# A change to a kernel

A Trainium2 kernel in Tile for eight cores. Each change is traced through the code before it is run; then its result is given, and at the end why.

## The inputs

From the reference program:

~~~python
D_MODEL = 2048
BATCH = 1
SEQ = 256
DEPTH = 2
GRID_W = 64
CTX_LEN = 256
N_BRANCH = 4
BRANCH_W = 512
HEAD_DIM = 64
NA_HEADS = BRANCH_W // HEAD_DIM
NA_WIN_ROWS = 8
NA_WIN_COLS = 16
POOL_SIZES = (2, 4, 8, 16)
POOL_GROUP = BRANCH_W // len(POOL_SIZES)
GQA_Q_HEADS = BRANCH_W // HEAD_DIM
GQA_KV_HEADS = 2
Q_BLOCK = 128
ROPE_THETA = 10000.0
CONV_WIDTH = 31
EPS = 1e-6
PROJ_PARTS = (
    ("a_k", BRANCH_W), ("a_v", BRANCH_W),
    ("c_k", GQA_KV_HEADS * HEAD_DIM), ("c_v", GQA_KV_HEADS * HEAD_DIM),
    ("a_q", BRANCH_W), ("c_q", BRANCH_W),
    ("a_gate", BRANCH_W), ("b_in", BRANCH_W), ("b_gate", BRANCH_W),
    ("c_gate", BRANCH_W), ("d_glu", 2 * BRANCH_W), ("d_gate", BRANCH_W),
    ("merge", N_BRANCH * D_MODEL),
)
KV_COLS = 2 * BRANCH_W + 2 * GQA_KV_HEADS * HEAD_DIM
IN_COLS = sum(w for _, w in PROJ_PARTS)
kernel_name = "hybrid_parallel_gated_diffusion_block"
_drawn_inputs = setup_float32
def setup_float32(seed: int = 0) -> dict:
    key = jax.random.key(0)
    ks = jax.random.split(key, 24)
    f = jnp.float32
    nrm = lambda k, shape, s: jax.random.normal(k, shape, f) * s
    return {
        "x": nrm(ks[0], (BATCH, SEQ, D_MODEL), 1.0),
        "c": nrm(ks[1], (BATCH, D_MODEL), 1.0),
        "ctx": nrm(ks[2], (BATCH, CTX_LEN, D_MODEL), 1.0),
        "c_ctx": nrm(ks[3], (D_MODEL,), 1.0),
        "w_ada": nrm(ks[4], (DEPTH, D_MODEL, 3 * D_MODEL), D_MODEL ** -0.5),
        "b_ada": nrm(ks[5], (DEPTH, 3 * D_MODEL), 0.01),
        "g_pre": 1.0 + nrm(ks[6], (DEPTH, D_MODEL), 0.05),
        "g_post": 1.0 + nrm(ks[7], (DEPTH, D_MODEL), 0.05),
        "w_in": nrm(ks[8], (DEPTH, D_MODEL, IN_COLS), D_MODEL ** -0.5),
        "na_rpb": nrm(ks[9], (DEPTH, NA_HEADS, 2 * NA_WIN_ROWS - 1, 2 * NA_WIN_COLS - 1), 0.1),
        "pool_w": nrm(ks[10], (DEPTH, len(POOL_SIZES), POOL_GROUP, POOL_GROUP), POOL_GROUP ** -0.5),
        "pool_scale": 1.0 + nrm(ks[11], (DEPTH, BRANCH_W), 0.1),
        "q_norm": 1.0 + nrm(ks[12], (DEPTH, HEAD_DIM), 0.05),
        "k_norm": 1.0 + nrm(ks[13], (DEPTH, HEAD_DIM), 0.05),
        "conv_w": nrm(ks[14], (DEPTH, CONV_WIDTH, BRANCH_W), CONV_WIDTH ** -0.5),
        "conv_b": nrm(ks[15], (DEPTH, BRANCH_W), 0.01),
        "conv_ln_g": 1.0 + nrm(ks[16], (DEPTH, BRANCH_W), 0.05),
        "conv_ln_b": nrm(ks[17], (DEPTH, BRANCH_W), 0.01),
        "conv_pw": nrm(ks[18], (DEPTH, BRANCH_W, BRANCH_W), BRANCH_W ** -0.5),
        "w_branch": nrm(ks[19], (DEPTH, N_BRANCH, BRANCH_W, D_MODEL), BRANCH_W ** -0.5),
        "w_out": nrm(ks[20], (DEPTH, D_MODEL, D_MODEL), D_MODEL ** -0.5),
    }
def setup_float32(seed=0):
    import zlib
    import numpy as np
    out = dict(_drawn_inputs(seed))
    spreads = {}
    factors = {'b_ada': 3.121,
     'na_rpb': 8.0,
     'q_norm': 8.0,
     'k_norm': 8.0,
     'conv_b': 8.0,
     'conv_ln_g': 2.957,
     'conv_ln_b': 8.0}
    for name, (base, spread) in spreads.items():
        noise = np.random.default_rng([zlib.crc32(name.encode()), seed]).standard_normal(out[name].shape)
        drawn = base * np.exp(spread * noise) if base else spread * noise
        out[name] = __import__('jax').numpy.asarray(drawn.astype(out[name].dtype))
    for name, factor in factors.items():
        out[name] = (out[name] * factor).astype(out[name].dtype)
    return out
def setup_inputs():
    return {k: jnp.asarray(v).astype(jnp.bfloat16) for k, v in setup_float32(0).items()}
~~~

## The kernel

This version passes the check below. Parts that the changes do not touch are left out, as marked.

~~~python
import sys
import numpy as np
import ml_dtypes
from concourse import mybir
import concourse.bass as bass
BF = mybir.dt.bfloat16
F32 = mybir.dt.float32
I32 = mybir.dt.int32
AF = mybir.ActivationFunctionType
OP = mybir.AluOpType
AX = mybir.AxisListType
EPS = 1e-6
GRID = 64
def input_shard_spec():
    return {}
def _consts():
    p = np.arange(128)
    cb = np.zeros((128, 384), np.float32)
    cb[:, 0:128] = np.eye(128)
    cb[:, 128:256] = (p[:, None] // 64 == p[None, :] // 64) / 512.0
    cb[:, 256:384] = np.eye(128) + np.roll(np.eye(128), 64, axis=1)
    cf = np.zeros((128, 512), np.float32)
# ... lines 23 to 26 left out
    C = np.zeros((256, 64), np.float32)
    S = np.zeros((256, 64), np.float32)
# ... lines 29 to 51 left out
def kernel(tc, ins, outs):
    nc = tc.nc
    V, A, G, T = nc.vector, nc.scalar, nc.gpsimd, nc.tensor
# ... lines 55 to 68 left out
    GRP = [list(range(8))]
# ... lines 70 to 73 left out
    ade = nc.dram_tensor("ade", [8, 2048], F32)
    brow = nc.dram_tensor("brow", [2, 7, 64 * 127], BF)
    from contextlib import ExitStack
    with ExitStack() as st:
        P1 = st.enter_context(tc.sbuf_pool(name="p1", bufs=1))
        PB = st.enter_context(tc.sbuf_pool(name="pb", bufs=3))
        P2 = st.enter_context(tc.sbuf_pool(name="p2", bufs=2))
        PJ = st.enter_context(tc.psum_pool(name="pj", bufs=2))
        SY = st.enter_context(tc.psum_pool(name="sy", bufs=2))
        TP = st.enter_context(tc.psum_pool(name="tp", bufs=1))
        MS = st.enter_context(tc.psum_pool(name="ms", bufs=1))
        MG = st.enter_context(tc.psum_pool(name="mg", bufs=2))
        def ps(pool, shape, dt=F32):
            fr = sys._getframe(1)
            nm = fr.f_code.co_name + "".join(str(fr.f_locals.get(k, "")) for k in ("l", "s", "which"))
            return pool.tile(shape, dt, name="ps_" + nm, tag="t_" + pool.name)
        def ld(dst, src, eng=None):
            return (eng or sy).dma_start(out=dst, in_=src)
        def mm(o, l, r, first, last):
            T.matmul(o, lhsT=l, rhs=r, start=first, stop=last)
        identf = P1.tile([128, 128], F32, name="identf")
        cbt = P1.tile([128, 384], BF, name="cbt_s")
        ld(cbt[:], cb_d[:, :], nc.scalar)
        cft = P1.tile([128, 512], F32, name="cft_s")
        ident = cbt[:, 0:128]
        blkln = cbt[:, 128:256]
        rt = []
        for l in range(2):
            r = P1.tile([128, 128], BF, name=f"rt{l}")
            G.memset(r[:], 0.0)
            rt.append(r)
        wfill = P1.tile([128, 512], BF, name="wfill", tag="jk")
        V.memset(wfill[:], 0.0)
        rc = P1.tile([128, 128], BF, name="rc")
        G.memset(rc[:], 0.0)
        rc2 = P1.tile([128, 128], BF, name="rc2")
        nh_ = P1.tile([128, 4], F32, name="nh")
# ... lines 111 to 114 left out
        ld(rc[16:32, :], c_ctx[:].rearrange("(k p) -> k p", p=128), ae)
        def ldrow(r, nm, l, of, eng=None):
            off = o256 if eng is None else a256
            ld(rc[r:r + 2, :] if r < 40 else rc2[r:r + 2, :],
               ins[nm][l, ds(off + of, 256)].rearrange("(k p) -> k p", p=128), eng)
# ... lines 120 to 123 left out
        xts = [P1.tile([128, 2, 2048], BF, name=f"xt{s}", tag=("wb", "GA")[s]) for s in range(2)]
        xt = lambda i: xts[i // 2][:, i % 2, :]
        w_ada = ins["w_ada"]
        st.enter_context(tc.manual_schedule(engines={mybir.EngineType.SP}))
        man = st.enter_context(ExitStack())
        man.enter_context(tc.manual_schedule(engines={mybir.EngineType.SP, mybir.EngineType.PE}))
        def load_ada(l, of, nm, tag, nk=4):
            wa = P1.tile([128, 16, 256], BF, name=nm, tag=tag)
            for k0 in range(0, 16, nk):
                ld(wa[:, k0:k0 + nk, :],
                   w_ada[l, k0 * 128:(k0 + nk) * 128, ds(o256 + of, 256)].rearrange("(k p) c -> p k c", p=128))
            return wa
# ... lines 136 to 140 left out
        def wslice(l, off, n):
            return w_in[l, :, ds(off, n)].rearrange("(k p) c -> p k c", p=128)
        GSPEC = {
# ... lines 144 to 153 left out
        def loadw(l, g, gate=None):
            n, parts = GSPEC[g]
            w = P1.tile([128, 16, n], BF, name=f"w_{g}{l}", tag=f"w_{g}")
            if gate is not None:
                V.tensor_copy(w[0:1, 0, 0:1], gate)
            for c0, off, wd in parts:
                nk = {64: 8, 128: 8, 256: 4}[wd]
                for k0 in range(0, 16, nk):
                    ld(w[:, k0:k0 + nk, c0:c0 + wd],
                       w_in[l, k0 * 128:(k0 + nk) * 128, ds(off(), wd)].rearrange("(k p) c -> p k c", p=128))
            return w
        W = {}
# ... lines 166 to 168 left out
        L = [dict(), dict()]
        def load_small(l):
            d = L[l]
            two = lambda a, n: a.unsqueeze(1).broadcast_to([n, 2, 64])
            row = lambda a, b: rt[l][a:b, :].rearrange("r (h p) -> r h p", h=2)
            ld(row(48, 63), ins["conv_w"][l, 0:30, ds(o64, 64)].rearrange("(j s) c -> j s c", s=2))
            ld(rt[l][63:64, 0:64], ins["conv_w"][l, 30:31, ds(o64, 64)])
            ld(row(64, 72), two(ins["conv_ln_g"][l, :].rearrange("(r p) -> r p", p=64), 8))
            ld(row(72, 80), two(ins["conv_ln_b"][l, :].rearrange("(r p) -> r p", p=64), 8))
            ld(row(80, 81), two(ins["conv_b"][l:l + 1, ds(o64, 64)], 1))
            ld(row(81, 82), two(ins["pool_scale"][l:l + 1, ds(o64, 64)], 1))
        def load_small2(l):
            d = L[l]
            d["pw"] = pw = P1.tile([128, 8, 64], BF, name=f"pw{l}", tag="pw")
            d["plw"] = plw = P1.tile([128, 128], BF, name=f"plw{l}", tag="plw")
            d["gn"] = gn = P1.tile([128, 2, 64], BF, name=f"gn{l}", tag="gn")
            ld(gn[:, 0, :], ins["k_norm"][l:l + 1, :].broadcast_to([128, 64]))
            ld(gn[:, 1, :], ins["q_norm"][l:l + 1, :].broadcast_to([128, 64]))
            ld(plw[:].rearrange("p (h c) -> p h c", h=2),
               ins["pool_w"][l].rearrange("g k c -> (g k) c")[ds(ogr, 128), ds(ohalf, 64)].unsqueeze(1).broadcast_to([128, 2, 64]))
            for hh in range(2):
                ld(pw[hh * 64:hh * 64 + 64, :, :], ins["conv_pw"][l, :, ds(o64, 64)].rearrange("(r p) c -> p r c", p=64))
        def load_rpb(l, step, eng):
            d = L[l]
            if step == 0:
                d["lr"] = lr = P1.tile([64, 7, 127], BF, name=f"lr{l}", tag="lsq")
# ... lines 195 to 198 left out
            else:
                d["bt"] = bt = P1.tile([128, 8, 64], BF, name=f"bt{l}", tag="bt")
# ... lines 201 to 203 left out
        def prep_small(l, need_c):
            d = L[l]
            tp = ps(TP, [128, 128], BF)
            T.transpose(tp[:], rt[l][:], ident)
            ct = P1.tile([128, 128], F32, name=f"ct{l}")
            d["ct"] = ct
            V.tensor_copy(ct[:, 48:96], tp[:, 48:96])
            D2 = P1.tile([128, 16, 128], BF, name=f"D2{l}", tag="D2")
            for eng, a, b in ((V, 0, 10), (G, 10, 16)):
                eng.tensor_tensor(out=D2[:, a:b], in0=cbt[:, 256:384].unsqueeze(1).broadcast_to([128, b - a, 128]),
                                  in1=ct[:, 48 + a:48 + b].unsqueeze(2).broadcast_to([128, b - a, 128]), op=OP.mult)
            d["D2"] = D2
        def prep_small2(l):
            d = L[l]
            bias = P1.tile([128, 2, 4, 64], BF, name=f"bias{l}", tag="bias")
            for qt in range(2):
                V.tensor_tensor(out=bias[:, qt], in0=d["bt"][:, 3 - 2 * qt:7 - 2 * qt, :],
                                in1=cft[:, 384:448].unsqueeze(1).broadcast_to([128, 4, 64]), op=OP.add)
            d["bias"] = bias
            gn = P1.tile([128, 2, 64], F32, name=f"gnf{l}", tag="gnf")
            V.tensor_copy(gn[:, 0, :], d["gn"][:, 0, :])
            V.tensor_scalar(out=gn[:, 1, :], in0=d["gn"][:, 1, :], scalar1=0.125, scalar2=None, op0=OP.mult)
            Cg = P1.tile([128, 2, 2, 64], F32, name=f"Cg{l}", tag="Cg")
            Sg = P1.tile([128, 2, 2, 64], F32, name=f"Sg{l}", tag="Sg")
            V.tensor_tensor(out=Cg[:], in0=cft[:, 128:256].rearrange("p (t d) -> p t d", t=2).unsqueeze(2).broadcast_to([128, 2, 2, 64]),
                            in1=gn[:].unsqueeze(1).broadcast_to([128, 2, 2, 64]), op=OP.mult)
            gr = gn[:].rearrange("p k (a h i) -> p (k a) h i", a=2, h=2)
            sc = cft[:, 256:384].rearrange("p (t a h i) -> p t a h i", t=2, a=2, h=2)
            for tt in range(2):
                for k in range(2):
                    for h in range(2):
                        V.tensor_tensor(
                            out=Sg[:, tt, k, :].rearrange("p (a h i) -> p a h i", a=2, h=2)[:, :, h, :],
                            in0=sc[:, tt, :, h, :],
                            in1=gn[:, k, :].rearrange("p (a h i) -> p a h i", a=2, h=2)[:, :, 1 - h, :], op=OP.mult)
            d.update(gnf=gn, Cg=Cg, Sg=Sg)
        def loadb(l):
            wb = P1.tile([128, 2, 8, 256], BF, name=f"wb{l}", tag="wb")
            for pr, lo, hi in ((0, 0, 1), (1, 3, 2)):
                for hh, br in ((0, lo), (1, hi)):
                    for r0 in (0, 4):
                        ld(wb[hh * 64:hh * 64 + 64, pr, r0:r0 + 4],
                           ins["w_branch"][l, br, r0 * 64:r0 * 64 + 256, ds(o256, 256)].rearrange("(r p) c -> p r c", p=64))
            return wb
        def loado(l):
            wo = P1.tile([128, 2, 2048], BF, name=f"wo{l}", tag="wo")
            for k in range(2):
                for q in range(4):
                    ld(wo[:, k, q * 512:(q + 1) * 512], ins["w_out"][l, ds(o256 + 128 * k, 128), q * 512:(q + 1) * 512])
            return wo
        AB = P1.tile([128, 8, 8], F32, name="AB")
        CV = {}
        for key in ((0, 0), (0, 1)):
            CV[key] = P1.tile([128, 8, 128], BF, name="cv%d%d" % key, tag="cv%d" % key[1])
        big = lambda nm: PB.tile([128, 8, 512], BF, name=nm, tag="big")
        OG, ZA, HX = {}, {}, {}
        OG[0, 0], OG[0, 1], ZA[0, 0] = big("og00"), big("og01"), big("za00")
        tp = ps(TP, [128, 128], BF)
        T.transpose(tp[:], rc[:], ident)
        c0 = P1.tile([128, 40], F32, name="c0")
        V.tensor_copy(c0[:], tp[:, 0:40])
        th0 = P1.tile([128, 32], F32, name="th0")
# ... lines 266 to 268 left out
        scv = P1.tile([128, 16, 4], BF, name="scv")
        thk = th0[:].rearrange("p (v k) -> p k v", v=2)
        V.tensor_copy(scv[:, :, 0:2], thk)
        V.tensor_tensor(out=scv[:, :, 2:4], in0=thk, in1=scv[:, :, 0:2], op=OP.subtract)
        V.tensor_scalar(out=c0[:, 36:38], in0=c0[:, 36:38], scalar1=1.0, scalar2=None, op0=OP.add)
        xT = [P1.tile([128, 16, 256], BF, name=f"xT{s}", tag=f"xT{s}") for s in range(2)]
        rs = P1.tile([128, 4], F32, name="rs0")
        def prenorm(i):
            ss = P1.tile([128, 1], F32, name=f"ss{i}")
            junk = P1.tile([128, 2048], BF, name="junk", tag="mg%d" % (i % 2))
            if i % 2 == 0:
                A.activation(out=junk[:], in_=xt(i), func=AF.Square, accum_out=ss[:])
            else:
                V.scalar_tensor_tensor(out=junk[:], in0=xt(i), scalar=1.0, in1=xt(i),
                                       op0=OP.mult, op1=OP.mult, accum_out=ss[:])
            V.tensor_scalar(out=ss[:], in0=ss[:], scalar1=1.0 / 2048, scalar2=EPS, op0=OP.mult, op1=OP.add)
            G.tensor_tensor(out=rs[:, i:i + 1], in0=ss[:], in1=nhalf, op=OP.pow)
            V.tensor_scalar(out=xt(i), in0=xt(i), scalar1=rs[:, i:i + 1], scalar2=None, op0=OP.mult)
            for h in range(2):
                tq = ps(PJ, [128, 8, 128], BF)
                for j in range(8):
                    T.transpose(tq[:, j, :], xt(i)[:, (h * 8 + j) * 128:(h * 8 + j + 1) * 128], ident)
                o = xT[i // 2][:, h * 8:(h + 1) * 8, (i % 2) * 128:(i % 2) * 128 + 128]
                if h == 0:
                    V.tensor_copy(o, tq[:])
                else:
                    A.copy(o, tq[:])
        def adamm_mm(pa, was, j0, j1):
            for j in range(j0, j1):
                for kt in range(16):
                    mm(pa[:, j, :], was[j // 2][:, kt, (j % 2) * 128:(j % 2) * 128 + 128], scv[:, kt, :], kt == 0, kt == 15)
        def warm(n):
            p = ps(SY, [128, 512])
            for _ in range(n):
                mm(p[:], ident, wfill[:], True, True)
        def adamm_ev(pa, n):
            r = P1.tile([128, n, 2, 2], F32, name=f"ar{n}", tag="ar")
            V.tensor_copy(r[:], pa[:].rearrange("p j (a v) -> p j a v", a=2))
            V.tensor_tensor(out=r[:, :, 0], in0=r[:, :, 0], in1=r[:, :, 1], op=OP.add)
            return r
        def adamm(was, n):
            pa = ps(MG, [128, n, 4])
            adamm_mm(pa, was, 0, n)
            return adamm_ev(pa, n)
        pa_ps = ps(MG, [128, 4, 4])
        adamm_mm(pa_ps, wa0, 0, 2)
        prenorm(0)
# ... lines 316 to 318 left out
        abl = P1.tile([128, 2, 2, 2], F32, name="abl")
        for t in range(2):
            V.tensor_scalar(out=abl[:, t, 0, :], in0=pa[:, 2 + t, 0, :], scalar1=c0[:, 36 + t:37 + t],
                            scalar2=c0[:, 32 + t:33 + t], op0=OP.add, op1=OP.mult)
            V.tensor_scalar(out=abl[:, t, 1, :], in0=pa[:, t, 0, :], scalar1=c0[:, 34 + t:35 + t],
                            scalar2=None, op0=OP.add)
        col = st.enter_context(ExitStack())
        ccx = {}
        nsem = [0]
        def open_col(shared):
            col.close()
            ccx["cc"] = col.enter_context(tc.collective(replica_groups=GRP, shared_outs=shared, sems=len(shared) + 4))
            nsem[0] = 0
        open_col([AB[:], ade[:, :], CV[0, 0][:], CV[0, 1][:], OG[0, 0][:], OG[0, 1][:], ZA[0, 0][:]])
        def xchg(dst, src, pat, a2a=False):
            cc = ccx["cc"]
            s_ = cc.sems[nsem[0]]
            nsem[0] += 1
            kw = dict(rearrange=pat) if a2a else dict(repeat=pat)
            inc = cc.remote_dma_broadcast_einops(dst, src, remote_sem=s_, **kw)
            cc.wait_inc(s_, inc, acquire=[dst])
        xchg(AB[:], abl[:].rearrange("p a b c -> p (a b c)"), "R p f -> S p R f")
# ... lines 341 to 344 left out
        load_rpb(0, 0, sy)
        W[0, "qk"] = loadw(0, "qk")
        load_small(0)
        W[0, "tm"] = loadw(0, "tm")
# ... lines 349 to 353 left out
        PM = P1.tile([128, 2, 256], BF, name="PM")
        ld(PM[:], pm_d[:, :].rearrange("(g t) s -> g t s", t=256)[ds(pid // 2, 1)].rearrange("g (t p) s -> p (g t) s", p=128))
        G.memset(rc2[:], 0.0)
        for k, (l, of) in enumerate(ada2):
# ... lines 358 to 360 left out
        def modulate(s):
            lastv = lasta = lastg = None
            for kt in range(16):
                r, t = kt // 2, kt % 2
# ... lines 365 to 369 left out
                elif kt % 4 == 3:
                    lasta = A.activation(out=o, in_=o, func=AF.Identity, scale=a_, bias=b_)
                else:
                    lastv = V.tensor_scalar(out=o, in0=o, scalar1=a_, scalar2=b_, op0=OP.mult, op1=OP.add)
            return lastv, lasta, lastg
        def rhsT(l, s):
            if l == 0:
                return lambda kt: xT[s][:, kt, :]
            h = HX[s][:].rearrange("p S (k t) -> p S k t", k=16)
            return lambda kt: h[:, :, kt, :]
        def lhsTok(l, s):
            if l == 0:
                return lambda kt, tt: xT[s][:, kt, tt * 128:tt * 128 + 128]
            hc = st_(l, s).get("hc") or copy_hc(s)[0]
            return lambda kt, tt: hc[:, kt, tt * 128:tt * 128 + 128]
        def copy_hc(s):
            hc = P1.tile([128, 16, 256], BF, name=f"hc{s}", tag="wa")
            src = lambda tt: HX[s][:, tt * 4:tt * 4 + 4, :].rearrange("p S (k t) -> p S k t", k=16)
            dst = lambda tt: hc[:, :, tt * 128:tt * 128 + 128].rearrange("p k (S t) -> p S k t", S=4)
            a = V.tensor_copy(dst(0), src(0))
            b = A.copy(dst(1), src(1))
            st_(1, s)["hc"] = hc
            return hc, a, b
        def projT(l, s, o, w, c0_):
            f = rhsT(l, s)
            oo = o if l == 0 else o.rearrange("p (a b) -> p a b", b=32)
            for kt in range(16):
                last = T.matmul(oo, lhsT=w[:, kt, c0_:c0_ + 128], rhs=f(kt), start=kt == 0, stop=kt == 15)
            return last
        S = {}
        def st_(l, s):
            return S.setdefault((l, s), {})
        def layer_tiles(l):
            d = L[l]
            d["KT"] = P1.tile([128, 512], BF, name=f"KT{l}", tag="KT")
            G.memset(d["KT"][64:128, :], 0.0)
            d["KC"] = P1.tile([128, 512], BF, name=f"KC{l}", tag="KC")
            d["VU"] = P1.tile([128, 4, 256], BF, name=f"VU{l}", tag="VU")
            for s in range(2 if l == 0 else 1):
                aq = P1.tile([128, 256], BF, name=f"aq{l}{s}", tag=f"aq{s}")
                cq = P1.tile([128, 2, 256], BF, name=f"cq{l}{s}", tag=f"cq{s}")
                G.memset(aq[64:128, :], 0.0)
                U = P1.tile([128, 288], BF, name=f"U{l}{s}", tag=f"U{s}")
                G.memset(U[:], 0.0)
                st_(l, s).update(aq=aq, cq=cq, U=U)
        def do_glu(l, s, part=None):
            if part in (None, 0):
                st_(l, s)["glup"] = ps(PJ, [128, 256])
                last = projT(l, s, st_(l, s)["glup"][:], W[l, "glu"], 0)
            if part == 0:
                return last
            p = st_(l, s)["glup"]
            U = st_(l, s)["U"]
            th = P1.tile([64, 256], F32, name="gth", tag="sq")
            A.activation(out=th[:], in_=p[64:128, :], func=AF.Tanh, scale=0.5)
            V.scalar_tensor_tensor(out=U[0:64, 15:271], in0=th[:], scalar=1.0, in1=p[0:64, :],
                                   op0=OP.add, op1=OP.mult)
            V.tensor_copy(U[64:128, 14:270], U[0:64, 15:271])
        def do_qk(l, s, kv_only=False):
            p = ps(PJ, [128, 256])
            projT(l, s, p[:], W[l, "qk"], 0)
            if not kv_only:
                V.tensor_scalar(out=st_(l, s)["aq"][0:64, :], in0=p[0:64, :], scalar1=0.125, scalar2=None, op0=OP.mult)
            V.tensor_copy(L[l]["KT"][0:64, s * 256:(s + 1) * 256], p[64:128, :])
        def do_tm(l, s, kv_only=False):
            d = L[l]
            f = lhsTok(l, s)
            n = 256 if kv_only else 384
            qk = P1.tile([128, 2, 128], F32, name="qk", tag="qk")
            for tt in range(2):
                p = ps(PJ, [128, 384])
                for kt in range(16):
                    last = T.matmul(p[:, 0:n], lhsT=f(kt, tt), rhs=W[l, "tm"][:, kt, 0:n], start=kt == 0, stop=kt == 15)
                A.copy(qk[:, tt, :], p[:, 0:128])
                A.copy(d["VU"][:, s * 2 + tt, 0:n - 128], p[:, 128:n])
            sq = P1.tile([128, 4, 64], F32, name="sq", tag="sq")
            q4 = qk[:].rearrange("p t (k d) -> p (t k) d", k=2)
            G.tensor_tensor(out=sq[:], in0=q4, in1=q4, op=OP.mult)
            ms = P2.tile([128, 4], F32, name="qms", tag="qms")
            V.tensor_reduce(out=ms[:], in_=sq[:], axis=AX.X, op=OP.add)
            V.tensor_scalar(out=ms[:], in0=ms[:], scalar1=1.0 / 64, scalar2=EPS, op0=OP.mult, op1=OP.add)
            rr = P2.tile([128, 4], F32, name="qrr", tag="qrr")
            G.tensor_tensor(out=rr[:], in0=ms[:], in1=nh_[:], op=OP.pow)
            r1 = P1.tile([128, 4, 64], F32, name="r1", tag="r1")
            if s == 0:
                V.tensor_tensor(out=r1[:], in0=q4, in1=d["Cg"][:].rearrange("p t k d -> p (t k) d"), op=OP.mult)
                r2 = P1.tile([128, 4, 64], F32, name="r2", tag="r2")
                v8 = lambda a: a.rearrange("p t (a h i) -> p (t a) h i", a=2, h=2)
                for h in range(2):
                    V.tensor_tensor(out=v8(r2[:])[:, :, h, :], in0=v8(q4)[:, :, 1 - h, :],
                                    in1=v8(d["Sg"][:].rearrange("p t k d -> p (t k) d"))[:, :, h, :], op=OP.mult)
                V.tensor_tensor(out=r1[:], in0=r1[:], in1=r2[:], op=OP.add)
            else:
                V.tensor_tensor(out=r1[:].rearrange("p (t k) d -> p t k d", t=2),
                                in0=q4.rearrange("p (t k) d -> p t k d", t=2),
                                in1=d["gnf"][:].unsqueeze(1).broadcast_to([128, 2, 2, 64]), op=OP.mult)
            V.tensor_tensor(out=r1[:], in0=r1[:], in1=rr[:].unsqueeze(2).broadcast_to([128, 4, 64]), op=OP.mult)
            r1v = r1[:].rearrange("p (t k) d -> p t k d", t=2)
            q6 = P2.tile([128, 2, 6, 64], BF, name="q6", tag="q6")
            qb = r1v[:, :, 1:2, :].broadcast_to([128, 2, 2, 64])
            A.copy(q6[:, :, 0, :], r1v[:, :, 0, :])
            G.tensor_tensor(out=q6[:, :, 1, :], in0=r1v[:, :, 0, :], in1=q6[:, :, 0, :], op=OP.subtract)
            if not kv_only:
                V.tensor_copy(q6[:, :, 2:4, :], qb)
                V.tensor_tensor(out=q6[:, :, 4:6, :], in0=qb, in1=q6[:, :, 2:4, :], op=OP.subtract)
            tq = ps(TP, [128, 3, 256], BF)
            ne = 1 if kv_only else 3
            for e_ in range(ne):
                for tt in range(2):
                    T.transpose(tq[:, e_, tt * 128:(tt + 1) * 128], q6[:, tt, 2 * e_:2 * e_ + 2, :].rearrange("p k d -> p (k d)"), ident)
            V.tensor_copy(d["KC"][:, s * 256:(s + 1) * 256], tq[:, 0, :])
            if not kv_only:
                A.copy(st_(l, s)["cq"][:], tq[:, 1:3, :])
            return last
        def do_gates(l, s):
            p = ps(PJ, [128, 2, 256])
            for i in range(2):
                projT(l, s, p[:, i, :], W[l, "g"], i * 128)
            th = P1.tile([128, 2, 256], BF, name="sgt", tag="r2")
            A.activation(out=th[:], in_=p[:], func=AF.Tanh, scale=0.5)
            sg = P1.tile([128, 2, 256], BF, name=f"sg{l}{s}", tag=f"sg{s}")
            V.scalar_tensor_tensor(out=sg[:], in0=th[:], scalar=1.0, in1=p[:], op0=OP.add, op1=OP.mult)
            st_(l, s)["sg"] = sg
            st_(l, s)["og"] = P1.tile([128, 2, 256], BF, name=f"ogl{l}{s}", tag=f"ogl{s}")
        def do_conv(l, s):
            d, e = L[l], st_(l, s)
            p = ps(SY, [128, 256])
            for j in range(16):
                mm(p[:], d["D2"][:, j, :], e["U"][:, 2 * j:2 * j + 256], j == 0, j == 15)
            yl = P1.tile([128, 128], BF, name="yl", tag="yl")
            for h in range(2):
                hs = slice(h * 64, h * 64 + 64)
                V.tensor_scalar(out=yl[hs, :], in0=p[hs, h * 128:(h + 1) * 128], scalar1=0.5,
                                scalar2=d["ct"][hs, 80:81], op0=OP.mult, op1=OP.add)
            xchg(CV[l, s][:], yl[:], "R p f -> S p R f")
        def do_ln(l, s, split=False):
            d, e, cv = L[l], st_(l, s), CV[l, s]
            sq = P1.tile([128, 8, 128], BF, name="lsq", tag="lsq")
            V.tensor_tensor(out=sq[:], in0=cv[:], in1=cv[:], op=OP.mult)
            p = ps(MS, [128, 2, 128])
            for i, src in enumerate((cv, sq)):
                for r in range(8):
                    mm(p[:, i, :], blkln, src[:, r, :], r == 0, r == 7)
            m2 = P1.tile([128, 128], F32, name="m2", tag="m2")
            A.activation(out=m2[:], in_=p[:, 0, :], func=AF.Square)
            mu = P1.tile([128, 128], BF, name="mu", tag="mu")
            V.tensor_copy(mu[:], p[:, 0, :])
            bc = lambda a: a[:].unsqueeze(1).broadcast_to([128, 8, 128])
            w = P1.tile([128, 8, 128], BF, name="lw", tag="lw")
            G.tensor_tensor(out=w[:], in0=cv[:], in1=bc(mu), op=OP.subtract)
            v = P1.tile([128, 128], F32, name="lv", tag="lv")
            V.scalar_tensor_tensor(out=v[:], in0=p[:, 1, :], scalar=EPS, in1=m2[:], op0=OP.add, op1=OP.subtract)
            V.tensor_scalar(out=v[:], in0=v[:], scalar1=EPS, scalar2=None, op0=OP.max)
            y = P1.tile([128, 128], F32, name="ly", tag="ly")
            V.tensor_scalar(out=m2[:].bitcast(I32), in0=v[:].bitcast(I32), scalar1=1, scalar2=None,
                            op0=OP.logical_shift_right)
            V.tensor_scalar(out=y[:].bitcast(I32), in0=m2[:].bitcast(I32), scalar1=-1.0, scalar2=float(0x5f3759df),
                            op0=OP.mult, op1=OP.add)
            V.tensor_scalar(out=v[:], in0=v[:], scalar1=-0.5, scalar2=None, op0=OP.mult)
            yb = P1.tile([128, 128], BF, name="yb", tag="yb")
            for it in range(2):
                V.tensor_tensor(out=m2[:], in0=y[:], in1=y[:], op=OP.mult)
                V.tensor_tensor(out=m2[:], in0=m2[:], in1=v[:], op=OP.mult)
                V.scalar_tensor_tensor(out=(y if it == 0 else yb)[:], in0=m2[:], scalar=1.5, in1=y[:], op0=OP.add, op1=OP.mult)
            t = sq
            for hf in range(2):
                rs_ = slice(hf * 4, hf * 4 + 4)
                V.tensor_tensor(out=w[:, rs_], in0=w[:, rs_], in1=yb[:].unsqueeze(1).broadcast_to([128, 4, 128]), op=OP.mult)
                for r in range(hf * 4, hf * 4 + 4):
                    V.tensor_scalar(out=w[:, r, :], in0=w[:, r, :], scalar1=d["ct"][:, 64 + r:65 + r],
                                    scalar2=d["ct"][:, 72 + r:73 + r], op0=OP.mult, op1=OP.add)
                A.activation(out=t[:, rs_], in_=w[:, rs_], func=AF.Tanh, scale=0.5)
            for hf in range(2):
                rs_ = slice(hf * 4, hf * 4 + 4)
                V.scalar_tensor_tensor(out=w[:, rs_], in0=t[:, rs_], scalar=1.0, in1=w[:, rs_], op0=OP.add, op1=OP.mult)
            def pw():
                for h in range(2):
                    hs = slice(h * 64, h * 64 + 64)
                    pd = ps(SY, [128, 128])
                    for r in range(8):
                        mm(pd[0:64, :], d["pw"][hs, r, :], w[hs, r, :], r == 0, r == 7)
                    cs = slice(h * 128, h * 128 + 128)
                    V.scalar_tensor_tensor(out=e["og"][0:64, 1, cs], in0=pd[0:64, :], scalar=0.5,
                                           in1=e["sg"][0:64, 1, cs], op0=OP.mult, op1=OP.mult)
            if split:
                return pw
            pw()
        def do_pool(l, s):
            d, e = L[l], st_(l, s)
            p = ps(MS, [128, 256])
            for tt in range(2):
                mm(p[:], d["VU"][:, s * 2 + tt, 128:256], PM[:, tt, :], tt == 0, tt == 1)
            dT = P1.tile([128, 256], BF, name="dT", tag="dT")
            A.copy(dT[:], p[:])
            p2 = ps(MS, [128, 256])
            mm(p2[:], d["plw"][:], dT[:], True, True)
            V.scalar_tensor_tensor(out=e["og"][64:128, 0, :], in0=p2[64:128, :], scalar=d["ct"][64:128, 81:82],
                                   in1=e["sg"][64:128, 0, :], op0=OP.mult, op1=OP.mult)
        def do_attn(l, s, which):
            d, e = L[l], st_(l, s)
            q = e["aq"] if which == "a" else e["cq"]
            nk, k0 = (4, 0) if s == 0 else (2, 2)
            bias = d["bias"] if (which == "a" and s == 0) else None
            pt = P1.tile([128, 4, 256], BF, name="pt", tag="pt")
            for qt in range(2):
                qs = slice(qt * 128, qt * 128 + 128)
                sc = ps(SY, [128, 512])
                n = nk * 128
                if which == "a":
                    mm(sc[:, 0:n], q[:, qs], d["KT"][:, k0 * 128:k0 * 128 + n], True, bias is None)
                else:
                    for e_ in range(2):
                        mm(sc[:, 0:n], q[:, e_, qs], d["KC"][:, k0 * 128:k0 * 128 + n], e_ == 0, e_ == 1)
                if bias is not None:
                    mm(sc[:, 0:256], ident, bias[:, qt].rearrange("p j k -> p (j k)"), False, True)
                mx = P2.tile([128, 2], F32, name="mx", tag="mx")
                V.tensor_reduce(out=mx[:, 0:1], in_=sc[:, 0:n], axis=AX.X, op=OP.max, negate=True)
                pe = P2.tile([128, 512], BF, name="pe", tag="pe")
                A.activation(out=pe[:, 0:n], in_=sc[:, 0:n], func=AF.Exp, bias=mx[:, 0:1], accum_out=mx[:, 1:2])
                V.reciprocal(mx[:, 1:2], mx[:, 1:2])
                V.tensor_scalar(out=pe[:, 0:n], in0=pe[:, 0:n], scalar1=mx[:, 1:2], scalar2=None, op0=OP.mult)
                tq = ps(TP, [128, 4, 128], BF)
                for k in range(nk):
                    T.transpose(tq[:, k, :], pe[:, k * 128:(k + 1) * 128], ident)
                A.copy(pt[:, 0:nk, qs], tq[:, 0:nk, :])
            o = ps(MS, [128, 256])
            for k in range(nk):
                mm(o[:], d["VU"][:, k0 + k, 0:128], pt[:, k, :], k == 0, k == nk - 1)
            hs, i = (slice(0, 64), 0) if which == "a" else (slice(64, 128), 1)
            V.tensor_tensor(out=e["og"][hs, i, :], in0=o[hs, :], in1=e["sg"][hs, i, :], op=OP.mult)
        def send_og(l, s, i):
            xchg(OG[l, s][:, :, i * 256:(i + 1) * 256], st_(l, s)["og"][:, i, :], "R p f -> S p R f")
        def do_merge(l, s, bs=(0, 1, 3, 2)):
            if "mg" not in st_(l, s):
                st_(l, s)["mg"] = P1.tile([128, 4, 512], BF, name=f"mg{l}{s}", tag=f"mg{s}")
            mg = st_(l, s)["mg"]
            for b in bs:
                merge_mm(l, s, b, 0)
                merge_mm(l, s, b, 1)
        def merge_mm(l, s, b, mt):
            e = st_(l, s)
            if mt == 0:
                e["mgp"] = ps(MG, [128, 2, 256])
            projT(l, s, e["mgp"][:, mt, :], W[l, f"m{b}"], mt * 128)
            if mt == 1:
                A.activation(out=e["mg"][:, b, :], in_=e["mgp"][:].rearrange("p m t -> p (m t)"), func=AF.Tanh, scale=0.5)
        def do_branch(l, s, mid=None):
            mg, og, wb = st_(l, s)["mg"], OG[l, s], W[l, "b"]
            def half(pp, hh, pr, mts):
                hs = slice(hh * 64, hh * 64 + 64)
                for i, mt in enumerate(mts):
                    o = pp[:, i * 256:(i + 1) * 256]
                    yield [lambda r=r, o=o, mt=mt: mm(o, wb[hs, pr, r, mt * 128:(mt + 1) * 128],
                                                      og[hs, r, pr * 256:(pr + 1) * 256], r == 0, r == 7) for r in range(8)]
            def pair(pool, pr, mts):
                pp = [ps(pool, [128, 256 * len(mts)]) for _ in range(2)]
                for a, b in zip(half(pp[0], 0, pr, mts), half(pp[1], 1, pr, mts)):
                    for fa, fb in zip(a, b):
                        fa()
                        fb()
                return pp
            def gated(p, b, c0_, n, tag, nm):
                t = P1.tile([128, n], BF, name=nm, tag=tag)
                V.scalar_tensor_tensor(out=t[:], in0=mg[:, b, c0_:c0_ + n], scalar=1.0, in1=p[:], op0=OP.add, op1=OP.mult)
                return t
            p0 = pair(PJ, 0, (0, 1))
            if mid:
                mid()
            p1 = pair(MG, 1, (0,))
            acc = gated(p0[0], 0, 0, 512, "ya", "ya")
            t = gated(p0[1], 1, 0, 512, "yb0", "yb0")
            V.tensor_tensor(out=acc[:], in0=acc[:], in1=t[:], op=OP.add)
            yf = P1.tile([128, 2, 2, 128], BF, name="yf", tag="yf")
            pv = lambda a: a.rearrange("p (S t q) -> p S t q", S=8, t=2)
            for mt in range(2):
                if mt == 1:
                    p1 = pair(PJ, 1, (1,))
                ta = gated(p1[0], 3, mt * 256, 256, "yc0", "yc0")
                tb = gated(p1[1], 2, mt * 256, 256, "yc1", "yc1")
                V.tensor_tensor(out=ta[:], in0=ta[:], in1=acc[:, mt * 256:(mt + 1) * 256], op=OP.add)
                V.tensor_tensor(out=yf[:, mt].rearrange("p t (S q) -> p S t q", S=8), in0=pv(ta[:]), in1=pv(tb[:]), op=OP.add)
            return yf
        def do_out(l, s, acc):
            wo = W[l, "o"]
            zs = P1.tile([128, 4, 2, 512], BF, name="zs", tag="wa")
            tiles = {}
            def omm(cc_, tt, ko):
                if ko == 0:
                    tiles[cc_, tt] = ps((MG, PJ)[cc_ % 2], [128, 512])
                mm(tiles[cc_, tt][:], acc[:, ko, tt, :], wo[:, ko, cc_ * 512:(cc_ + 1) * 512], ko == 0, ko == 1)
            for cc_ in range(4):
                if cc_ == 0:
                    for ko in range(2):
                        for tt in range(2):
                            omm(cc_, tt, ko)
                for tt in range(2):
                    if cc_ > 0:
                        omm(cc_, tt, 0)
                        omm(cc_, tt, 1)
                    p = tiles[cc_, tt]
                    if tt == 0:
                        V.tensor_copy(zs[:, cc_, tt, :], p[:])
                    else:
                        A.copy(zs[:, cc_, tt, :], p[:])
                if cc_ % 2 == 1:
                    xchg(ZA[l, s][cc_ * 32 - 32:cc_ * 32 + 32], zs[:, cc_ - 1:cc_ + 1].rearrange("p c t f -> p (c t) f"),
                         "R (S p) q f -> S (q p) R f", a2a=True)
            return zs
        def rstd_of(src, scale, tag):
            jk = P1.tile([128, 512], BF, name="jk", tag="jk")
            s1 = P2.tile([128, 3], F32, name="s1", tag="s1")
            A.activation(out=jk[:], in_=src, func=AF.Square, accum_out=s1[:, 0:1])
            p = ps(MS, [128, 1])
            mm(p[:], blk32, s1[:, 0:1], True, True)
            V.tensor_scalar(out=s1[:, 1:2], in0=p[:], scalar1=scale, scalar2=EPS, op0=OP.mult, op1=OP.add)
            G.tensor_tensor(out=s1[:, 2:3], in0=s1[:, 1:2], in1=nhalf, op=OP.pow)
            return s1[:, 2:3]
        XN = {}
        post_mm = [None]
        def do_post(l, s):
            za = ZA[l, s]
            p = ps(PJ, [128, 512])
            for r in range(8):
                post_mm[0] = T.matmul(p[:], lhsT=ident, rhs=za[:, r, :], start=r == 0, stop=r == 7)
            r1 = rstd_of(p[:], 1.0 / (16 * 2048), "a")
            gi = s * 4 + (0 if l == 0 else 3)
            t = P1.tile([128, 512], F32, name="pt1", tag="lw")
            V.scalar_tensor_tensor(out=t[:], in0=p[:], scalar=r1, in1=GA[:, gi, :], op0=OP.mult, op1=OP.mult)
            if l == 1:
                fo = P1.tile([128, 512], BF, name="fo", tag="hb")
                V.tensor_tensor(out=fo[:], in0=t[:], in1=XN[0][:], op=OP.add)
                return fo
            xn = P1.tile([128, 512], F32, name=f"xn{s}", tag=("xn0", "lsq")[s])
            V.tensor_tensor(out=xn[:], in0=t[:], in1=xres[s][:], op=OP.add)
            XN[s] = xn
            r2 = rstd_of(xn[:], 1.0 / 2048, "b")
            V.scalar_tensor_tensor(out=t[:], in0=xn[:], scalar=r2, in1=GA[:, s * 4 + 2, :], op0=OP.mult, op1=OP.mult)
            hb = P1.tile([128, 512], BF, name="hb", tag="hb")
            V.tensor_tensor(out=hb[:], in0=t[:], in1=GA[:, s * 4 + 1, :], op=OP.add)
            tq = ps(TP, [128, 4, 128], BF)
            for j in range(4):
                T.transpose(tq[:, j, :], hb[:, j * 128:(j + 1) * 128], ident)
            hl = P1.tile([128, 512], BF, name="hl", tag="jk")
            V.tensor_copy(hl[:].rearrange("p (c j t) -> p c j t", c=4, j=4),
                          tq[:].rearrange("p j (c t) -> p c j t", c=4))
            xchg(HX[s][:], hl[:], "R p f -> S p R f")
            return hl
        after = lambda *a: [stk.enter_context(tc.issue_after(q.ins)) for q in a]
        layer_tiles(0)
        lasts = modulate(0)
        warm(4)
        glm = do_glu(0, 0, 0)
        with ExitStack() as stk:
            after(*lasts)
            do_glu(0, 0, 1)
            do_qk(0, 0)
            prenorm(2)
            prenorm(3)
            modulate(1)
            do_glu(0, 1)
        was = [load_ada(*ada2[k], f"wa1{k}", ("wa", "wo", "GA", "wb")[k]) for k in range(4)]
        for b in (0, 1, 3, 2):
            W[0, f"m{b}"] = loadw(0, f"m{b}")
        xres = [P1.tile([128, 512], BF, name=f"xres{s}") for s in range(2)]
        for s, src in ((0, x), (1, ctx)):
            for cc_ in range(4):
                ld(xres[s][cc_ * 32:cc_ * 32 + 32, :], src[0, ds(o32, 32), cc_ * 512:(cc_ + 1) * 512])
        man.close()
        with ExitStack() as stk:
            after(glm, *lasts)
            prep_small(0, True)
            for s in range(2):
                do_conv(0, s)
        do_qk(0, 1)
        prep_small2(0)
        for s in range(2):
            do_tm(0, s)
        c2 = P1.tile([128, 24], F32, name="c2")
        tp = ps(TP, [128, 128], BF)
        T.transpose(tp[:], rc2[:], ident)
        V.tensor_copy(c2[:, 0:16], tp[:, 40:56])
        V.tensor_scalar(out=c2[:, 4:6], in0=c2[:, 4:6], scalar1=1.0, scalar2=None, op0=OP.add)
        V.memset(c2[:, 10:12], 1.0)
        for k in (8, 14):
            V.tensor_scalar(out=c2[:, k:k + 2], in0=c2[:, k:k + 2], scalar1=0.25, scalar2=None, op0=OP.mult)
        do_gates(0, 0)
        do_pool(0, 0)
        do_attn(0, 0, "a")
        send_og(0, 0, 0)
        do_gates(0, 1)
        a2 = P1.tile([128, 2, 8], F32, name="a2")
        def ada_half(hf, was):
            r = adamm(was, 4)
            for h in range(2):
                o = a2[:, h, :].rearrange("p (v k) -> p k v", v=2)[:, 2 * hf:2 * hf + 2, :]
                rv = r[:].rearrange("p (k h) a v -> p h k a v", h=2)[:, h, :, 0, :]
                cc_ = lambda b: c2[:, b + 4 * hf:b + 4 * hf + 4].rearrange("p (k h) -> p h k", h=2)[:, h, :].unsqueeze(2).broadcast_to([128, 2, 2])
                V.tensor_tensor(out=o, in0=rv, in1=cc_(0), op=OP.add)
                V.tensor_tensor(out=o, in0=o, in1=cc_(8), op=OP.mult)
        ada_half(0, was[0:2])
        ada_half(1, was[2:4])
        tq = ps(MG, [8, 2, 128])
        for h in range(2):
            T.transpose(tq[:, h, :], a2[:, h, :], identf[:])
        rowb = P1.tile([8, 256], F32, name="rowb", tag="qk")
        V.tensor_copy(rowb[:], tq[:].rearrange("q h p -> q (h p)"))
        xchg(ade[:, :], rowb[:], "R q f -> S q (R f)")
        do_attn(0, 0, "c")
        do_ln(0, 0)
        send_og(0, 0, 1)
        W[0, "b"] = loadb(0)
        W[0, "o"] = loado(0)
        GA = P1.tile([128, 7, 512], F32, name="GA", tag="GA")
        for h in ((0, 4), (4, 7)):
            for cc_ in range(4):
                ld(GA[cc_ * 32:cc_ * 32 + 32, h[0]:h[1], :],
                   ade[h[0]:h[1], cc_ * 512:(cc_ + 1) * 512].unsqueeze(0).broadcast_to([32, h[1] - h[0], 512]))
        for g in ("glu", "qk"):
            W[1, g] = loadw(1, g)
        do_pool(0, 1)
        do_attn(0, 1, "a")
        send_og(0, 1, 0)
        do_attn(0, 1, "c")
        ln01 = do_ln(0, 1, split=True)
        do_merge(0, 0, (0, 1))
        do_merge(0, 0, (3, 2))
        def ln01_send():
            ln01()
            send_og(0, 1, 1)
        W[1, "tm"] = loadw(1, "tm")
        acc = do_branch(0, 0, ln01_send)
        zs = do_out(0, 0, acc)
        W[1, "g"] = loadw(1, "g", zs[0:1, 3, 1, 0:1])
        load_small(1)
        load_small2(1)
        for q in range(3):
            load_rpb(1, q, sy)
        HX[0] = P1.tile([128, 8, 512], BF, name="hx0", tag="xT0")
        ZA[0, 1] = big("za01")
        CV[1, 0] = P1.tile([128, 8, 128], BF, name="cv10", tag="cv0")
        open_col([HX[0][:], ZA[0, 1][:], CV[1, 0][:]])
        do_merge(0, 1, (0,))
        merge_mm(0, 1, 1, 0)
        hl0 = do_post(0, 0)
        with tc.issue_after(post_mm[0].ins):
            merge_mm(0, 1, 1, 1)
            do_merge(0, 1, (3, 2))
        for b in (0, 1, 3, 2):
            W[1, f"m{b}"] = loadw(1, f"m{b}", hl0[0:1, 0:1] if b == 0 else None)
        acc = do_branch(0, 1)
        W[1, "b"] = loadb(1)
        do_out(0, 1, acc)
        W[1, "o"] = loado(1)
        HX[1] = P1.tile([128, 8, 512], BF, name="hx1", tag="xT1")
        OG[1, 0], ZA[1, 0] = big("og10"), big("za10")
        layer_tiles(1)
        do_glu(1, 0)
        prep_small(1, False)
        do_conv(1, 0)
        open_col([HX[1][:], OG[1, 0][:], ZA[1, 0][:]])
        do_post(0, 1)
        do_qk(1, 0)
        prep_small2(1)
        do_gates(1, 0)
        do_tm(1, 0)
        _, h1, h2 = copy_hc(1)
        with ExitStack() as stk:
            after(h1, h2)
            do_ln(1, 0)
            do_pool(1, 0)
        do_merge(1, 0, (0, 1))
        kv_mm = do_tm(1, 1, kv_only=True)
        do_qk(1, 1, kv_only=True)
        do_attn(1, 0, "a")
        send_og(1, 0, 0)
        do_attn(1, 0, "c")
        send_og(1, 0, 1)
        with tc.issue_after(kv_mm.ins):
            do_merge(1, 0, (3, 2))
        acc = do_branch(1, 0)
        do_out(1, 0, acc)
        FIN = big("fin")
        open_col([FIN[:]])
        fo = do_post(1, 0)
        for hf in range(2):
            hs = slice(hf * 256, hf * 256 + 256)
            xchg(FIN[:, :, hs], fo[:, hs], "R p f -> S p R f")
        for hf in range(2):
            for cc_ in range(4):
                ld(out[0].rearrange("(S t) (c f) -> c t S f", t=32, c=4)[cc_][:, :, hf * 256:hf * 256 + 256],
                   FIN[cc_ * 32:cc_ * 32 + 32, :, hf * 256:hf * 256 + 256], (nc.sync, nc.scalar)[cc_ % 2])
        col.close()
~~~

## The check

Each version is built for the chip and then run in the instruction-level simulator with its race detector on. The run must end, and the outputs must be finite and agree with the reference within bounds. A version can fail by a data race, a semaphore race, a deadlock, NaN or inf, wrong values, a read of memory that it has not written, or a refusal by the build. The simulator fills memory that was never written with NaN and refuses most reads of bytes that still belong to an earlier tile. Tile gives a tile its slot at its first write; tiles of one tag take their slots in the order in which the code first writes them, while other ready work may be reordered; a deadlock over slots is found when the kernel is built.

## Change 1, to the kernel above

~~~diff
--- before.py
+++ after.py
@@ -297,10 +297,10 @@
             for j in range(j0, j1):
                 for kt in range(16):
                     mm(pa[:, j, :], was[j // 2][:, kt, (j % 2) * 128:(j % 2) * 128 + 128], scv[:, kt, :], kt == 0, kt == 15)
-        def warm(n):
+        def warm(n, src=None):
             p = ps(SY, [128, 512])
             for _ in range(n):
-                mm(p[:], ident, wfill[:], True, True)
+                mm(p[:], ident, wfill[:] if src is None else src, True, True)
         def adamm_ev(pa, n):
             r = P1.tile([128, n, 2, 2], F32, name=f"ar{n}", tag="ar")
             V.tensor_copy(r[:], pa[:].rearrange("p j (a v) -> p j a v", a=2))
@@ -427,16 +427,26 @@
             V.tensor_copy(U[64:128, 14:270], U[0:64, 15:271])
         def do_qk(l, s, kv_only=False):
             p = ps(PJ, [128, 256])
-            projT(l, s, p[:], W[l, "qk"], 0)
+            last = projT(l, s, p[:], W[l, "qk"], 0)
             if not kv_only:
                 V.tensor_scalar(out=st_(l, s)["aq"][0:64, :], in0=p[0:64, :], scalar1=0.125, scalar2=None, op0=OP.mult)
             V.tensor_copy(L[l]["KT"][0:64, s * 256:(s + 1) * 256], p[64:128, :])
+            return last
         def do_tm(l, s, kv_only=False):
+            g = tm_gen(l, s, kv_only)
+            while True:
+                try:
+                    next(g)
+                except StopIteration as e:
+                    return e.value
+        def tm_gen(l, s, kv_only=False):
             d = L[l]
             f = lhsTok(l, s)
             n = 256 if kv_only else 384
             qk = P1.tile([128, 2, 128], F32, name="qk", tag="qk")
             for tt in range(2):
+                if tt == 1:
+                    yield
                 p = ps(PJ, [128, 384])
                 for kt in range(16):
                     last = T.matmul(p[:, 0:n], lhsT=f(kt, tt), rhs=W[l, "tm"][:, kt, 0:n], start=kt == 0, stop=kt == 15)
@@ -472,6 +482,7 @@
             if not kv_only:
                 V.tensor_copy(q6[:, :, 2:4, :], qb)
                 V.tensor_tensor(out=q6[:, :, 4:6, :], in0=qb, in1=q6[:, :, 2:4, :], op=OP.subtract)
+            yield
             tq = ps(TP, [128, 3, 256], BF)
             ne = 1 if kv_only else 3
             for e_ in range(ne):
@@ -481,10 +492,14 @@
             if not kv_only:
                 A.copy(st_(l, s)["cq"][:], tq[:, 1:3, :])
             return last
-        def do_gates(l, s):
-            p = ps(PJ, [128, 2, 256])
-            for i in range(2):
-                projT(l, s, p[:, i, :], W[l, "g"], i * 128)
+        def do_gates(l, s, part=None):
+            if part in (None, 0):
+                p = st_(l, s)["gp"] = ps(PJ, [128, 2, 256])
+                projT(l, s, p[:, 0, :], W[l, "g"], 0)
+            if part == 0:
+                return
+            p = st_(l, s)["gp"]
+            projT(l, s, p[:, 1, :], W[l, "g"], 128)
             th = P1.tile([128, 2, 256], BF, name="sgt", tag="r2")
             A.activation(out=th[:], in_=p[:], func=AF.Tanh, scale=0.5)
             sg = P1.tile([128, 2, 256], BF, name=f"sg{l}{s}", tag=f"sg{s}")
@@ -687,10 +702,18 @@
         XN = {}
         post_mm = [None]
         def do_post(l, s):
+            g = post_gen(l, s)
+            while True:
+                try:
+                    next(g)
+                except StopIteration as e:
+                    return e.value
+        def post_gen(l, s):
             za = ZA[l, s]
             p = ps(PJ, [128, 512])
             for r in range(8):
                 post_mm[0] = T.matmul(p[:], lhsT=ident, rhs=za[:, r, :], start=r == 0, stop=r == 7)
+            yield
             r1 = rstd_of(p[:], 1.0 / (16 * 2048), "a")
             gi = s * 4 + (0 if l == 0 else 3)
             t = P1.tile([128, 512], F32, name="pt1", tag="lw")
@@ -702,10 +725,12 @@
             xn = P1.tile([128, 512], F32, name=f"xn{s}", tag=("xn0", "lsq")[s])
             V.tensor_tensor(out=xn[:], in0=t[:], in1=xres[s][:], op=OP.add)
             XN[s] = xn
+            yield
             r2 = rstd_of(xn[:], 1.0 / 2048, "b")
             V.scalar_tensor_tensor(out=t[:], in0=xn[:], scalar=r2, in1=GA[:, s * 4 + 2, :], op0=OP.mult, op1=OP.mult)
             hb = P1.tile([128, 512], BF, name="hb", tag="hb")
             V.tensor_tensor(out=hb[:], in0=t[:], in1=GA[:, s * 4 + 1, :], op=OP.add)
+            yield
             tq = ps(TP, [128, 4, 128], BF)
             for j in range(4):
                 T.transpose(tq[:, j, :], hb[:, j * 128:(j + 1) * 128], ident)
@@ -774,9 +799,11 @@
         rowb = P1.tile([8, 256], F32, name="rowb", tag="qk")
         V.tensor_copy(rowb[:], tq[:].rearrange("q h p -> q (h p)"))
         xchg(ade[:, :], rowb[:], "R q f -> S q (R f)")
+        ln00 = do_ln(0, 0, split=True)
         do_attn(0, 0, "c")
-        do_ln(0, 0)
+        ln00()
         send_og(0, 0, 1)
+        ln01 = do_ln(0, 1, split=True)
         W[0, "b"] = loadb(0)
         W[0, "o"] = loado(0)
         GA = P1.tile([128, 7, 512], F32, name="GA", tag="GA")
@@ -790,14 +817,12 @@
         do_attn(0, 1, "a")
         send_og(0, 1, 0)
         do_attn(0, 1, "c")
-        ln01 = do_ln(0, 1, split=True)
+        ln01()
+        send_og(0, 1, 1)
         do_merge(0, 0, (0, 1))
         do_merge(0, 0, (3, 2))
-        def ln01_send():
-            ln01()
-            send_og(0, 1, 1)
         W[1, "tm"] = loadw(1, "tm")
-        acc = do_branch(0, 0, ln01_send)
+        acc = do_branch(0, 0)
         zs = do_out(0, 0, acc)
         W[1, "g"] = loadw(1, "g", zs[0:1, 3, 1, 0:1])
         load_small(1)
@@ -823,23 +848,39 @@
         HX[1] = P1.tile([128, 8, 512], BF, name="hx1", tag="xT1")
         OG[1, 0], ZA[1, 0] = big("og10"), big("za10")
         layer_tiles(1)
-        do_glu(1, 0)
-        prep_small(1, False)
-        do_conv(1, 0)
-        open_col([HX[1][:], OG[1, 0][:], ZA[1, 0][:]])
-        do_post(0, 1)
-        do_qk(1, 0)
-        prep_small2(1)
-        do_gates(1, 0)
-        do_tm(1, 0)
-        _, h1, h2 = copy_hc(1)
-        with ExitStack() as stk:
-            after(h1, h2)
-            do_ln(1, 0)
+        open_l1 = lambda: open_col([HX[1][:], OG[1, 0][:], ZA[1, 0][:]])
+        with tc.manual_schedule(engines={mybir.EngineType.SP, mybir.EngineType.PE}):
+            do_glu(1, 0)
+            prep_small(1, False)
+            do_qk(1, 0)
+            do_conv(1, 0)
+            open_l1()
+            pg = post_gen(1 - 1, 1)
+            next(pg)
+            do_gates(1, 0, 0)
+            next(pg)
+            do_gates(1, 0, 1)
+            next(pg)
+            prep_small2(1)
+            tg = tm_gen(1, 0)
+            next(tg)
+            for _ in pg:
+                pass
+            ln10 = do_ln(1, 0, split=True)
+            next(tg)
+            do_merge(1, 0, (0,))
+            merge_mm(1, 0, 1, 0)
+            for _ in tg:
+                pass
+            merge_mm(1, 0, 1, 1)
             do_pool(1, 0)
-        do_merge(1, 0, (0, 1))
-        kv_mm = do_tm(1, 1, kv_only=True)
-        do_qk(1, 1, kv_only=True)
+            tg = tm_gen(1, 1, True)
+            next(tg)
+            next(tg)
+            kv_mm = do_qk(1, 1, kv_only=True)
+            for _ in tg:
+                pass
+            ln10()
         do_attn(1, 0, "a")
         send_og(1, 0, 0)
         do_attn(1, 0, "c")
@@ -850,6 +891,7 @@
         do_out(1, 0, acc)
         FIN = big("fin")
         open_col([FIN[:]])
+        warm(10, W[1, "o"][:, 0, 0:512])
         fo = do_post(1, 0)
         for hf in range(2):
             hs = slice(hf * 256, hf * 256 + 256)
~~~

### Trace

1. The diff, hunk by hunk.
 - `warm` gains `src`; the tile is still one SY tile.
 - `do_qk` returns its last matmul.
 - `do_tm` becomes a driver over `tm_gen`, which yields before `tt == 1` and before the TP tile `tq`.
 - `do_gates` splits at its two `projT` calls, keeping its PJ tile in `st_(l, s)["gp"]`.
 - `do_post` drives `post_gen`, with three yields.
 - Layer 0: `do_ln(0, 0)` is split, and it and `do_ln(0, 1)` are hoisted (tags lsq, lw, m2, mu, lv, ly, yb; pool MS). `send_og(0, 1, 1)` moves ahead of the merges, and `do_branch` loses `mid`.
 - Layer 1: a block manual on SP and PE interleaves everything; `after(h1, h2)` and the explicit `copy_hc(1)` go; `kv_mm` becomes a `do_qk` matmul.
 - End: `warm(10, W[1, "o"][:, 0, 0:512])`.

2. Do the generators run every piece exactly once? `post_gen(0, 1)` yields three times; three `next(pg)` calls and `for _ in pg` run its four segments. `tm_gen(1, 0)` yields twice: `next`, `next`, then the loop. `tm_gen(1, 1, True)` gets the same three drives. For l == 1, `post_gen` returns `fo` after one yield, and the driver passes on `e.value`. `do_post(0, 0)` therefore still returns `hl` for `hl0[0:1, 0:1]`, and `post_mm[0]` is set in segment one. `1 - 1` is 0. Nothing is skipped.

3. Does hoisting `ln01` overwrite `w` of `ln00`? Both use tag "lw" in P1, one slot. The order is `do_ln(0,0)`, attention c, `ln00()` reading `w`, then `do_ln(0,1)`, whose first write to its `w` follows that last read. The next "lw" writer is `pt1` in `do_post(0, 0)`, after `ln01()`. For "lsq" the order is lsq00, lsq01, then `lr1` from `load_rpb(1, 0)`, as before. `e["sg"]`, `e["og"]` and `CV[0, 1]` come from `do_gates(0, 1)` and `do_conv(0, 1)`, both earlier. One live tile per tag at a time.

4. Does the earlier `send_og(0, 1, 1)` send a half-written tile? Its source is `og[:, 1, :]`: partitions 64:128 from `do_attn(0, 1, "c")`, 0:64 from `ln01()`, both preceding it. Semaphores in the first collective: 7 + 4 = 11. Printed exchanges: AB 1, conv 2, og 4, ade 1, `do_out(0,0)` 2, total 10. In the second, 7 against hl0, two of `do_out(0,1)`, one conv: 4. In the third, 7 against hl1, two og, two ZA: 5. The conv still precedes `open_l1()` and the `hl1` exchange still follows it, so each lands in its former collective.

5. Can PE in fixed order wait on a PJ slot that only a later PE instruction frees? PJ has two. The order is glup, qk, post `p`, `gp`, tm tt0, tm tt1, and so on. `p` takes glup's slot, freed by `do_glu`'s ACT and Vector reads. `gp` takes the one freed by the two `do_qk` copies. tm tt0 needs post `p` released: its last reader is `V.scalar_tensor_tensor(out=t[:], in0=p[:], scalar=r1`, which needs the MS matmul of `rstd_of` in segment two, placed before tm tt0 on PE. tt1 needs `gp` released after tanh and `sg`, both of which need only the second `projT`, before tt0. No cycle.

6. TP and MS, one slot each. TP: prep_small's `tp`, post's `tq` (segment four, after tm tt0), tm(1,0)'s `tq`, tm(1,1)'s `tq`; each is evacuated by copies that need nothing later on PE. MS: rstd a, rstd b, the ln pair, pool `p`, pool `p2`. The ln tile's last reader is the `lv` instruction, depending only on earlier work. In the pool, `dT` is copied out before `p2`. MG: m0 fills, tanh reads, then m1 has the other slot. SY: conv, then two `pd`. These drain in order too.

7. Shared SBUF tags across the interleave. "lsq": `lr1`, `xn1` (segments two and three), then `sq` of `do_ln(1, 0)`, after the whole of `pg`. `xn1` is last read in segment three; layer 1 uses only `XN[0]`. "lw": `pt1` ends at `hb` in segment three, and `w` follows, living until `ln10()` with no other "lw" between. "r2": `sgt` from gates, finished by `sg`, then `r2` in the second tm segment. "sq": `gth`, then tm's `sq`. "wa": zs of `do_out(0,1)`, hc0, hc1. hc0's last read is tt1 of tm(1,0); hc1 is created by `lhsTok(1, 1)`'s `or copy_hc(s)[0]` at the first `next` of the second `tg`, later. "jk": two junk tiles, then `hl`. Each new tile follows its predecessor's last reader.

8. Is anything read before it exists? `do_pool(1, 0)` reads `VU[:, 0:2, 128:256]`, written in both tm(1,0) segments with n = 384, and needs `sg` and `og` from gates part 1: done. `tm_gen(1, 1)` reads HX[1] through hc1 behind `cc.wait_inc(s_, inc, acquire=[dst])`, traced with segment four. With `kv_only`, `ne = 1`, so only q6 slots 0 and 1 are read, both written. `merge_mm(1, 0, 1, 1)` follows its mt 0. `prep_small2(1)` precedes `tm_gen(1, 0)`'s use of Cg, Sg.

9. Cross-core hang? Fixed PE waits on remote data at post (ZA[0,1], sent from `do_out(0, 1)`), at ln (CV[1,0], sent before `open_l1`) and at the second tm (HX[1], sent after segment four). Every core sends each before its own PE reaches the matching wait, with identical code, so no ring of waits. Closing a used collective inside a PE-manual block is new; its instructions are not printed. The first `open_col` ran inside such a block, but its `col.close()` was empty. That stays as residual doubt, not a fault.

10. Removed order: `after(h1, h2)` only steered engine queues; the data edges stay. `kv_mm` from `do_qk` returns a matmul, so `.ins` exists as for the others.

11. `warm(10, ...)`: `ident` [128,128] against [128,512] bf16, output 512 fp32, which the Trainium skill gives as exactly one bank. The columns are fully written by `loado(1)`'s k = 0, q = 0 DMA. `wo` has no later writer. Nobody reads the SY tile, each matmul starts afresh, and PE completes in order.

12. No fault was found. The riskiest new access is `w` in "lw" held open until `ln10()`, closed by no other "lw" tile being traced in between; next is the collective closed inside manual order. The forecast is a pass.

Verdict before the run: it passes the check (chance of passing: 83 in 100).

### Result

The version passed the check.

## Why change 1 passed

A near version deadlocked:

~~~text
concourse.bass_interp.DeadlockException: Deadlock detected!
Tile jk_1753 (needed by I-1755, InstActivation from kernel.py::696) is waiting for a slot of tag 'jk' (without tag= or offset=, a tile's tag is its name) of pool 'p1' (bufs=1); all of that tag's slots are held by wfill_130.
If the tiles on a line above must be live at the same time, raise bufs= for their tag or give some of them another tag.
Core 0, ins I-1757, InstMatmult from kernel.py::93 deadlocked waiting for instruction I-1755, InstActivation from kernel.py::696 to complete in instruction I-1757
[cut]
~~~

From that version to this one:

~~~diff
--- before.py
+++ after.py
@@ -298,8 +298,8 @@
                 for kt in range(16):
                     mm(pa[:, j, :], was[j // 2][:, kt, (j % 2) * 128:(j % 2) * 128 + 128], scv[:, kt, :], kt == 0, kt == 15)
-        def warm(n):
+        def warm(n, src=None):
             p = ps(SY, [128, 512])
             for _ in range(n):
-                mm(p[:], ident, wfill[:], True, True)
+                mm(p[:], ident, wfill[:] if src is None else src, True, True)
         def adamm_ev(pa, n):
             r = P1.tile([128, n, 2, 2], F32, name=f"ar{n}", tag="ar")
@@ -892,5 +892,5 @@
         FIN = big("fin")
         open_col([FIN[:]])
-        warm(10)
+        warm(10, W[1, "o"][:, 0, 0:512])
         fo = do_post(1, 0)
         for hf in range(2):
~~~

The riskiest place is the added `warm` call at the end. The old body read `wfill[:]`, and `wfill` is a P1 tile with `tag="jk"`, one slot. That tag is also taken by `jk` in `rstd_of` and by `hl` in `post_gen`. A tile keeps its slot until its last reader, so a late read of `wfill` keeps the slot while the earlier `jk` tiles need it.

The near version shows this: `jk_1753`, needed by an activation, waits for tag 'jk', "all of that tag's slots are held by wfill_130", and a matmul waits on that activation. The activation is the Square in `rstd_of`. Tiles of one tag are first written in code order and `wfill` still holds the slot, so it is the first such Square, in `do_post(0, 0)`. The near version's `warm(10)` cannot run ahead of it: its SY tile comes after layer 1's SY tiles, whose inputs need that `jk` tile, yet the slot passes on only after `warm(10)`: a cycle.

The line that prevents it is `mm(p[:], ident, wfill[:] if src is None else src, True, True)` with `W[1, "o"][:, 0, 0:512]`. That is `wo` of layer 1, written by `loado(1)`, with no later tile of tag "wo". The last reader of `wfill` is then `warm(4)`, before any `jk` tile. The message gives the one slot of the tag with `bufs=1` and its holder; Tile releases a slot only after the last access to the tile that holds it.

On a chip. No chip run of this version is shown, and a pass in the simulator leaves that open.

The trace in hindsight. The forecast was right, but the deciding point is only half reached. Step 11 establishes that `wo` is written and has no later writer; it does not say why `src` is needed. Step 7 lists '"jk": two junk tiles, then `hl`' and omits `wfill`, the tag's first tile, which the near version shows to be the danger. The rule it closes with holds once `wfill` is counted, because `warm(4)` is its last reader.

Step 4's total of 10 against 11 is right. Step 9's doubt about closing a collective inside a manual block is settled by the pass, for the build and simulator only; it and step 10 rest partly on unprinted builder behaviour. Step 9's list of remote data leaves out `HX[0]`, which `do_glu(1, 0)` reads first inside the block; it is sent by `do_post(0, 0)`, before the block, so the conclusion stands. Step 12 ranks the "lw" tile and the closed collective as the risks and leaves out "jk".

To carry over. When a late read of an early tile is added, list every tile of that tag written in between; with `bufs=1` the read deadlocks them if it cannot run before they are written, so the operand should then come from a tag with no tile written in between, or `bufs=` be raised for the tag.
